# A change to a kernel

A Trainium2 kernel in Tile. Each change is traced through the code before it is run; then its result is given, and at the end why.

## The inputs

From the reference program:

~~~python
D_MODEL = 1024
BATCH = 1
SEQ = 1024
DEPTH = 2
GRID_W = 64
CTX_LEN = 256
N_HEADS_A = 4
DH_A = 64
DV_A = 2 * DH_A
WIDTH_A = N_HEADS_A * DV_A
N_HEADS_B = 4
DK_B = 64
DV_B = 64
WIDTH_BK = N_HEADS_B * DK_B
WIDTH_B = N_HEADS_B * DV_B
FN_GROUPS = 4
FN_GROUP_DIM = 64
WIDTH_C = FN_GROUPS * FN_GROUP_DIM
MIX_WIDTH = WIDTH_A + WIDTH_B + WIDTH_C
PROJ_SIZES = (WIDTH_A, WIDTH_A, WIDTH_A, WIDTH_BK, WIDTH_BK, WIDTH_BK, WIDTH_B, WIDTH_B, WIDTH_C)
PROJ_WIDTH = 3 * WIDTH_A + 3 * WIDTH_BK + 2 * WIDTH_B + WIDTH_C
D_FF = 2816
CONV_W = 3
Q_BLOCK = 128
CHUNK = 64
ROPE_BASE = 10000.0
EPS = 1e-6
kernel_name = 'hybrid_diffattn_hgrn2_fnet_convffn_dit'
_drawn_inputs = setup_inputs
def setup_inputs(seed: int = 0) -> dict:
    key = jax.random.key(seed)
    ks = jax.random.split(key, 20)
    f32 = jnp.float32
    def nrm(k, shape, s):
        return s * jax.random.normal(k, shape, f32)
    return {
        'x': nrm(ks[0], (BATCH, SEQ, D_MODEL), 1.0),
        'c': nrm(ks[1], (BATCH, D_MODEL), 1.0),
        'ctx': nrm(ks[2], (BATCH, CTX_LEN, D_MODEL), 1.0),
        'c_ctx': nrm(ks[3], (D_MODEL,), 1.0),
        'w_ada': nrm(ks[4], (DEPTH, D_MODEL, 6 * D_MODEL), 0.5 * D_MODEL ** -0.5),
        'b_ada': nrm(ks[5], (DEPTH, 6 * D_MODEL), 0.02),
        'norm1_w': 1.0 + nrm(ks[6], (DEPTH, D_MODEL), 0.05),
        'norm2_w': 1.0 + nrm(ks[7], (DEPTH, D_MODEL), 0.05),
        'w_in': nrm(ks[8], (DEPTH, D_MODEL, PROJ_WIDTH), D_MODEL ** -0.5),
        'lam_qk': nrm(ks[9], (DEPTH, 4, DH_A), 0.1),
        'subln_w': 1.0 + nrm(ks[10], (DEPTH, DV_A), 0.05),
        'lb_param': nrm(ks[11], (DEPTH, 2, WIDTH_BK), 0.5),
        'hgrn_norm_w': 1.0 + nrm(ks[12], (DEPTH, DV_B), 0.05),
        'w_fnet': nrm(ks[13], (DEPTH, WIDTH_C, WIDTH_C), WIDTH_C ** -0.5),
        'w_out': nrm(ks[14], (DEPTH, MIX_WIDTH, D_MODEL), MIX_WIDTH ** -0.5),
        'w_up': nrm(ks[15], (DEPTH, D_MODEL, 2 * D_FF), D_MODEL ** -0.5),
        'conv_w': jnp.array([0.0, 1.0, 0.0], f32)[None, :, None] + nrm(ks[16], (DEPTH, CONV_W, 2 * D_FF), 0.2),
        'conv_b': nrm(ks[17], (DEPTH, 2 * D_FF), 0.02),
        'w_down': nrm(ks[18], (DEPTH, D_FF, D_MODEL), D_FF ** -0.5),
        'final_norm_w': 1.0 + nrm(ks[19], (D_MODEL,), 0.05),
    }
def setup_inputs(seed=0):
    import zlib
    import numpy as np
    out = dict(_drawn_inputs(seed))
    spreads = {}
    factors = {'norm1_w': 2.907,
     'lam_qk': 8.0,
     'subln_w': 4.249,
     'hgrn_norm_w': 8.0,
     'conv_b': 6.539,
     'norm2_w': 4.65}
    for name, (base, spread) in spreads.items():
        noise = np.random.default_rng([zlib.crc32(name.encode()), seed]).standard_normal(out[name].shape)
        drawn = base * np.exp(spread * noise) if base else spread * noise
        out[name] = __import__('jax').numpy.asarray(drawn.astype(out[name].dtype))
    for name, factor in factors.items():
        out[name] = (out[name] * factor).astype(out[name].dtype)
    return out
~~~

## The kernel

This version passes the check below. Parts that the changes do not touch are left out, as marked.

~~~python
import math
from contextlib import ExitStack
import concourse.bass as bass
import concourse.tile as tile
from concourse import mybir
from concourse._compat import with_exitstack
F32 = mybir.dt.float32
F32R = mybir.dt.float32r
AF = mybir.ActivationFunctionType
ALU = mybir.AluOpType
AX = mybir.AxisListType
PSUM = bass.MemoryType.PSUM
P = 128
D = 1024
KD = D // P
CTX = 256
LAT = 1024
T = CTX + LAT
DEPTH = 2
NH = 4
DH = 64
CH = 64
NLEV = 7
SG = 256
EB, AHEAD, PC = 2, 1, 1
DFF = 2816
NF = DFF // P
EPS = 1e-6
LAT_CH = [(256, 512), (768, 512)]
CTX_CH = [(0, 256)]
SM = {}
_n = 0
for _l in range(DEPTH):
    for _name, _w in (("b_ada", 48), ("n1", 8), ("n2", 8), ("cw", 132), ("cb", 44), ("sub", 1), ("hg", 1), ("lb", 4)):
# ... lines 35 to 41 stand in the diff
    CST[_name] = (_n, _w)
    _n += _w
NCST = _n
ROPE_ORDER = [*range(0, 16), *range(32, 48), *range(16, 32), *range(48, 64)]
W_TILES = [*range(8), *range(12, 18), *range(20, 24)]
WT = {n: i for i, n in enumerate(W_TILES)}
def segs(chunks):
    return [(t0 + a, SG) for t0, n in chunks for a in range(0, n, SG)]
def cap(t, off, *dims):
# ... lines 51 to 57 stand in the diff
    cp = ctx.enter_context(tc.tile_pool(name="const", bufs=1))
    wp = ctx.enter_context(tc.tile_pool(name="w", bufs=3))
    dp = ctx.enter_context(tc.tile_pool(name="dram", bufs=1, space=bass.MemoryType.DRAM))
    cs = cp.tile([P, NCST], F32, name="cs")
    sm = cp.tile([P, NSM], F32, name="sm")
    DMA.dma_start(out=sm, in_=small)
    DMA.dma_start(out=cs, in_=cst)
    def C(name):
        o, w = CST[name]
        return cs[:, o:o + w]
    ident, ones, bdiag = C("id"), C("ones"), C("bd")
    eps_t = cp.tile([P, 1], F32, name="eps_t")
    V.memset(eps_t, EPS)
    one_t = cp.tile([P, 1], F32, name="one_t")
    V.memset(one_t, 1.0)
    vd = [dp.tile([3, T, 256], F32, name=f"vd{l}") for l in range(DEPTH)]
    pj = [dp.tile([NH, 2, P, T], F32, name=f"pj{l}") for l in range(DEPTH)]
    ud = [dp.tile([2, P, T], F32, name=f"ud{l}") for l in range(DEPTH)]
    mgd = [dp.tile([8, P, T], F32, name=f"mgd{l}") for l in range(DEPTH)]
    xsd = dp.tile([KD, P, T], F32, name="xsd")
    csd = dp.tile([2, D], F32, name="csd")
    mod = [[cp.tile([P, 48], F32, name=f"mod{l}_{s}") for s in range(2)] for l in range(DEPTH)]
    scl = [[cp.tile([P, 16], F32, name=f"scl{l}_{s}") for s in range(2)] for l in range(DEPTH)]
# ... lines 81 to 83 left out
    def mark(label):
        if dbg is not None:
            dbg(label)
    def modcol(l, s, part, k):
        return mod[l][s][:, part * 8 + k: part * 8 + k + 1]
    def load_w(src, n=1024):
        raw = wp.tile([P, 1024], F32, tag="wr", bufs=2, name="wr")
        DMA.dma_start(out=raw[:, :n], in_=src)
        hi = wp.tile([P, 1024], F32R, tag="wh", name="wh")
        S.copy(out=hi[:, :n], in_=raw[:, :n])
        lo = wp.tile([P, 1024], F32R, tag="wl", bufs=2, name="wl")
        G.tensor_tensor(out=lo[:, :n], in0=raw[:, :n], in1=hi[:, :n], op=ALU.subtract)
        return hi, lo
    def terms3(kw):
        first, second = [], []
        for w, c, h in kw:
            first += [(w[0][:, c:c + P], h[0]), (w[0][:, c:c + P], h[1])]
            second.append((w[1][:, c:c + P], h[0]))
        return first + second
    def ada_tiles(pool, l, s, tiles, cb, eng_of, bufs=2):
        for n in tiles:
            raw = pool.tile([P, D], F32, tag="adaw", bufs=bufs, name="adaw")
            DMA.dma_start(out=raw, in_=wada[l, n])
            for si in s:
                acc = mod[l][si][:, n:n + 1]
                junk = pool.tile([P, D], F32, tag="adaj", bufs=1, name="adaj")
                if eng_of() is V:
                    V.scalar_tensor_tensor(out=junk, in0=raw, scalar=1.0, in1=cb[si], op0=ALU.mult, op1=ALU.mult, accum_out=acc)
# ... lines 112 to 128 stand in the diff
            t = pool.tile([P, D], F32, tag=f"cb{s}", bufs=1, name="cb")
            DMA.dma_start(out=t, in_=csd[s].partition_broadcast(P))
            cb.append(t)
        return cb
# ... lines 133 to 174 stand in the diff
        last = l == DEPTH - 1
        lo = 256 if last else 0
        both = LAT_CH + CTX_CH
        qch = LAT_CH if last else both
        epool = tc.tile_pool(name=f"stage{l}", bufs=2, side="right")
        ep = epool.__enter__()
        with tc.tile_pool(name=f"psg{l}", bufs=3, space=PSUM) as psg:
            def gemm(nt, chunks, evac):
                w = load_w(win[l, nt])
                for t0, n in chunks:
                    ps = psg.tile([P, 512], F32, tag="g", name="g")
                    for i, (a, b) in enumerate(terms3([(w, k * P, hs[k]) for k in range(KD)])):
                        PE.matmul(ps[:, :n], lhsT=a, rhs=b[:, t0:t0 + n], start=(i == 0), stop=(i == 3 * KD - 1))
                    evac(ps[:, :n], t0, n)
            def gemm_v(j):
                ws = [load_w(winv[l, j, i]) for i in range(2)]
                terms = []
                for i, w in enumerate(ws):
                    for k in range(4):
                        for wi, hi in ((0, 0), (0, 1), (1, 0)):
                            terms.append((wi, hs[i * 4 + k][hi], w[wi][:, k * 256:(k + 1) * 256]))
                terms.sort(key=lambda x: x[0])
                for i in range(T // P):
                    ps = psg.tile([P, 512], F32, tag="g", name="gv")
                    for m, (_, a, b) in enumerate(terms):
                        PE.matmul(ps[:, :256], lhsT=a[:, i * P:(i + 1) * P], rhs=b, start=(m == 0), stop=(m == len(terms) - 1))
                    st = ep.tile([P, 512], F32, tag="st", name="st")
                    S.copy(out=st[:, :256], in_=ps[:, :256])
                    DMA.dma_start(out=vd[l][j, i * P:(i + 1) * P, :], in_=st[:, :256])
            def spill(dst):
                def f(ps, t0, n):
                    st = ep.tile([P, 512], F32, tag="st", name="st")
                    S.copy(out=st[:, :n], in_=ps)
                    DMA.dma_start(out=dst[:, t0:t0 + n], in_=st[:, :n])
# ... lines 209 to 212 left out
            with tc.tile_pool(name=f"psx{l}", bufs=5, space=PSUM) as psx:
                with tc.tile_pool(name=f"hgrn{l}", bufs=1, side="right") as gp:
                    mark("hgrn0")
                    hgrn_pair(l, 0, gp, psx, gemm, gemm_v, both, qch)
                    mark("fill0")
                    head(0)
                    head(1)
                    mark("hgrn1")
# ... lines 221 to 226 left out
                zpools = [tc.tile_pool(name=f"za{l}", bufs=1, side="right")]
                zps = [zpools[0].__enter__()]
                rpool = tc.tile_pool(name=f"rope{l}", bufs=2, side="right")
# ... lines 230 to 237 left out
                def late(h):
# ... lines 239 to 241 left out
                    for isq in range(2):
                        for t0, n in (qch if isq else CTX_CH + LAT_CH):
                            cs_ = slice(t0, t0 + n)
                            raw = rpp.tile([P, 512], F32, tag="raw", bufs=1, name="raw")
                            DMA.dma_start(out=raw[:, :n], in_=pj[l][h, isq, :, cs_])
                            if t0 >= CTX:
                                rp = rpp.tile([P, 2, 512], F32, tag="rp", bufs=1, name="rp")
                                DMA.dma_start(out=rp, in_=rope[:, :, t0 - CTX:t0 - CTX + n])
                                rot = rpp.tile([P, 512], F32, tag="rot", bufs=1, name="rot")
                                for b in range(4):
                                    DMA.dma_start(out=rot[b * 32:b * 32 + 32, :], in_=pj[l][h, isq, (b ^ 1) * 32:(b ^ 1) * 32 + 32, cs_])
                                V.tensor_tensor(out=raw, in0=raw, in1=rp[:, 0, :], op=ALU.mult)
                                G.tensor_tensor(out=rot, in0=rot, in1=rp[:, 1, :], op=ALU.mult)
                                V.tensor_tensor(out=raw, in0=raw, in1=rot, op=ALU.add)
                            hi = rpp.tile([P, 512], F32R, tag="hi", bufs=1, name="hi")
                            lw = rpp.tile([P, 512], F32R, tag="lw", bufs=1, name="lw")
                            scale = DH ** -0.5 if isq else 1.0
                            S.activation(out=hi[:, :n], in_=raw[:, :n], func=AF.Copy, scale=scale)
                            V.scalar_tensor_tensor(out=lw[:, :n], in0=raw[:, :n], scalar=scale, in1=hi[:, :n], op0=ALU.mult, op1=ALU.subtract)
                            for c in range(2):
                                r, ro = rows[c], rows[1 - c]
                                to = [(zq, r, hi), (zq, ro, hi), (zl, r, lw)] if isq else [(zk, r, hi), (zk, ro, lw)]
                                for z, rr, part in to:
                                    DMA.dma_start(out=z[rr, c, cs_].bitcast(F32), in_=part[r, :n].bitcast(F32))
                    return zk, zq, zl
                mark("fnet")
                with tc.tile_pool(name=f"fnet{l}", bufs=1, side="right") as fp:
                    fnet(l, fp, psx, not last)
                    mark("fill2")
                    ztiles(0)
                    zs = [late(0)]
                    head(3)
                    gemm_v(1)
                hpool.__exit__(None, None, None)
        zpools.append(tc.tile_pool(name=f"zb{l}", bufs=1, side="right"))
        zps.append(zpools[1].__enter__())
        ztiles(1)
        MA = (4, 5, 6)
        with tc.tile_pool(name=f"mga{l}", bufs=len(MA), side="left") as mga:
            with tc.tile_pool(name=f"att{l}", bufs=2, side="left") as ap, tc.tile_pool(name=f"psa{l}", bufs=2, space=PSUM) as pst:
                mark("att")
                attention(l, ap, zs, lambda h: zs.append(late(h)), pst)
                mark("mga")
                ms = load_merge(l, MA, mga, last)
            zpools[1].__exit__(None, None, None)
            rpool.__exit__(None, None, None)
            zpools[0].__exit__(None, None, None)
            epool.__exit__(None, None, None)
            xpool = tc.tile_pool(name=f"x{l + 1}", bufs=1, side="right")
            xp = xpool.__enter__()
# ... lines 292 to 304 stand in the diff
            mh = mgp.tile([P, T], F32R, tag="mh", name="mh")
            ml = mgp.tile([P, T], F32R, tag="ml", name="ml")
            for t0, n in LAT_CH + ([] if last else CTX_CH):
                raw = mgp.tile([P, 512], F32, tag="mraw", bufs=2, name="mraw")
                DMA.dma_start(out=raw[:, :n], in_=mgd[l][k, :, t0:t0 + n])
                S.copy(out=mh[:, t0:t0 + n], in_=raw[:, :n])
# ... lines 311 to 317 stand in the diff
            w = load_w(wout[l, d])
            for t0, n in LAT_CH + ([] if last else CTX_CH):
                ps = psg.tile([P, 512], F32, tag="g", name="g")
                for i, (a, b) in enumerate(terms3([(w, k * P, m) for k, m in ms])):
# ... lines 322 to 327 stand in the diff
        S.activation(out=w[:, :n], in_=w[:, :n], func=AF.Exp, scale=-1.0)
        S.activation(out=w[:, :n], in_=w[:, :n], func=AF.Ln, bias=one_t)
        g = gp.tile([P, 512], F32, tag="g", bufs=2, name="g")
        V.scalar_tensor_tensor(out=g[:, :n], in0=ps, scalar=0.0, in1=w[:, :n], op0=ALU.min, op1=ALU.subtract)
        if want_m:
            V.scalar_tensor_tensor(out=w[:, :n], in0=ps, scalar=0.0, in1=w[:, :n], op0=ALU.max, op1=ALU.add)
        return g, w
    def hgrn_pair(l, p, gp, psx, gemm, gemm_v, both, qch):
        last = l == DEPTH - 1
        NCK = T // CH
        kk = gp.tile([P, 2, T], F32, tag="kk", name="kk")
        uw = gp.tile([P, 2, T], F32, tag="uw", name="uw")
        tb = gp.tile([P, 2, NCK], F32, tag="tb", name="tb")
        q = gp.tile([P, T], F32, tag="q", name="q")
        vt = gp.tile([P, T // P, P], F32, tag="vt", name="vt")
        ds = gp.tile([P, 2, NCK, CH], F32, tag="ds", name="ds")
        def zev(d):
            def f(ps, t0, n):
                g, m = logsig(gp, ps, n, True)
                if last:
                    i = d * 2 + p
                    a, l1, l1a = (lbt[:, j, i:i + 1] for j in range(3))
                    S.activation(out=kk[:, d, t0:t0 + n], in_=m[:, :n], func=AF.Exp, scale=-1.0, bias=l1)
                    S.activation(out=m[:, :n], in_=g[:, :n], func=AF.Abs, bias=l1a)
                    S.activation(out=m[:, :n], in_=m[:, :n], func=AF.Exp, scale=-1.0)
                    S.activation(out=m[:, :n], in_=m[:, :n], func=AF.Ln, bias=one_t)
                    V.tensor_scalar(out=g[:, :n], in0=g[:, :n], scalar1=l1, scalar2=a, op0=ALU.add, op1=ALU.max)
                    V.tensor_tensor(out=g[:, :n], in0=g[:, :n], in1=m[:, :n], op=ALU.add)
                else:
                    S.activation(out=kk[:, d, t0:t0 + n], in_=m[:, :n], func=AF.Exp, scale=-1.0)
                V.tensor_tensor_scan(out=uw[:, d, t0:t0 + n], data0=C("rst")[:, :n], data1=g[:, :n], initial=0.0,
                                     op0=ALU.mult, op1=ALU.add)
                c0, nk = t0 // CH, n // CH
                V.tensor_copy(out=tb[:, d, c0:c0 + nk], in_=uw[:, d, t0:t0 + n].rearrange("p (c t) -> p c t", t=CH)[:, :, CH - 1])
                if d == 1:
                    V.tensor_tensor(out=uw[:, 1, t0:t0 + n], in0=uw[:, 1, t0:t0 + n], in1=g[:, :n], op=ALU.subtract)
            return f
        def qev(ps, t0, n):
            S.copy(out=q[:, t0:t0 + n], in_=ps)
        def gev(ps, t0, n):
            g, _ = logsig(gp, ps, n, False)
            S.activation(out=g[:, :n], in_=g[:, :n], func=AF.Exp)
            V.tensor_tensor(out=g[:, :n], in0=ps, in1=g[:, :n], op=ALU.mult)
            DMA.dma_start(out=mgd[l][4 + p, :, t0:t0 + n], in_=g[:, :n])
# ... lines 372 to 379 left out
        for t0, n in segs(both):
            g0, ng = t0 // P, n // P
            kt = gp.tile([P, 2, SG], F32, tag="A", bufs=2, name="kt")
# ... lines 383 to 409 left out
        S.activation(out=dec, in_=tb, func=AF.Exp)
# ... lines 411 to 416 left out
        before = [{orders[d][i]: orders[d][i - 1] for i in range(1, NCK)} for d in range(2)]
# ... lines 418 to 420 left out
        for t0, n in segs(qch):
            g0, ng, c0, nk = t0 // P, n // P, t0 // CH, n // CH
            e2 = gp.tile([P, 2, SG], F32, tag="A", bufs=2, name="e2")
# ... lines 424 to 434 left out
            for lev in range(NLEV):
                A = gp.tile([P, SG], F32, tag=f"LA{lev}", bufs=1, name="LA")
# ... lines 437 to 471 left out
            for g in range(ng):
                for j in range(2):
                    c = c0 + 2 * g + j
                    ops = psx.tile([P, CH], F32, tag="x", name="ops")
                    for h in range(2):
                        r = slice(h * 64, h * 64 + 64)
                        todo = [d for d in range(2) if c in before[d]]
# ... lines 479 to 485 left out
            sq = gp.tile([P, SG], F32, tag="sq", bufs=1, name="sq")
# ... lines 487 to 498 left out
    def fnet(l, fp, psx, with_ctx):
        wf = fp.tile([P, 2, 256], F32, name="wf")
        DMA.dma_start(out=wf, in_=wfn[l])
        cm = fp.tile([P, 2, 2, P], F32, name="cm")
        DMA.dma_start(out=cm, in_=chm)
        alt = fp.tile([P, 512], F32, name="alt")
        DMA.dma_start(out=alt, in_=dft[2, 0, :, 0, :])
        for t0, L, s in ranges(with_ctx):
# ... lines 507 to 513 left out
            for i in range(2):
# ... lines 515 to 524 left out
                for lt in range(0, nl, 2):
                    n2 = min(2, nl - lt)
# ... lines 527 to 562 left out
    def attention(l, ap, zs, more, pst):
        last = l == DEPTH - 1
# ... lines 565 to 609 left out
        def values(h, qt, nk, mx, es_):
# ... lines 611 to 614 left out
            if qt % 3 == PC:
                G.tensor_scalar(out=es_[1][:, :nk], in0=es_[1][:, :nk], scalar1=mx[:, 2:3], scalar2=None, op0=ALU.mult)
                G.tensor_tensor(out=es_[0][:, :nk], in0=es_[0][:, :nk], in1=es_[1][:, :nk], op=ALU.add)
            else:
                V.scalar_tensor_tensor(out=es_[0][:, :nk], in0=es_[1][:, :nk], scalar=mx[:, 2:3], in1=es_[0][:, :nk], op0=ALU.mult, op1=ALU.add)
            at = ap.tile([P, 10, P], F32, tag="at", name="at")
            for b in range(0, nk // P, 4):
                nb = min(4, nk // P - b)
                tp = pst.tile([P, 512], F32, tag="t", name="tp")
                for j in range(nb):
                    PE.transpose(tp[:, j * P:(j + 1) * P], es_[0][:, (b + j) * P:(b + j + 1) * P], ident)
                S.copy(out=at[:, b:b + nb, :], in_=tp[:, :nb * P].rearrange("p (j v) -> p j v", v=P))
            op = pst.tile([P, P], F32, tag="t", name="op")
            for j in range(nk // P):
                PE.matmul(op, lhsT=at[:, j, :], rhs=vt[:, j, :], start=(j == 0), stop=(j == nk // P - 1))
            V.tensor_copy(out=oh[:, qt, :], in_=op)
            jk = ap.tile([P, P], F32, tag="jk", name="jk")
            S.activation(out=jk, in_=op, func=AF.Square, accum_out=st[:, 2, qt:qt + 1])
# ... lines 633 to 637 left out
        def finish():
            h, qt, a = pend.pop(0)
            values(h, qt, *a)
            if qt == qts[-1]:
                post(h)
        for h, qt in work:
            if qt == qts[0]:
                mark(f"att{h}")
            pend.append((h, qt, scores(h, qt)))
            if h + 1 < NH and qt == qts[2]:
                prep(h + 1)
            if len(pend) > AHEAD:
                finish()
        while pend:
            finish()
    def gemm_t(psp, terms, with_ctx, evac):
        pl = psp.tile([P, 1024], F32, tag="gl", bufs=3, name="gl")
        nt = len(terms)
        for i, (t0, n) in enumerate(LAT_CH):
            for j, (a, b) in enumerate(terms):
                PE.matmul(pl[:, i * 512:i * 512 + n], lhsT=a, rhs=b[:, t0:t0 + n], start=(j == 0), stop=(j == nt - 1))
        pc = None
        if with_ctx:
            pc = psp.tile([P, 256], F32, tag="gc", bufs=2, name="gc")
            for j, (a, b) in enumerate(terms):
                PE.matmul(pc, lhsT=a, rhs=b[:, 0:256], start=(j == 0), stop=(j == nt - 1))
# ... lines 664 to 673 stand in the diff
                terms = terms3([(w, k * P, hs[k]) for k in range(KD)])
                cv = fp.tile([P, T], F32, tag="cv", bufs=3, name="cv")
                def tap(j):
                    return sm[:, cw + nt * 3 + j:cw + nt * 3 + j + 1]
                def ev(ps, t0, n, s):
                    S.activation(out=cv[:, t0:t0 + n], in_=ps, func=AF.Identity, scale=tap(1), bias=sm[:, cb + nt:cb + nt + 1])
                    V.scalar_tensor_tensor(out=cv[:, t0 + 1:t0 + n], in0=ps[:, 0:n - 1], scalar=tap(0), in1=cv[:, t0 + 1:t0 + n], op0=ALU.mult, op1=ALU.add)
                    V.scalar_tensor_tensor(out=cv[:, t0:t0 + n - 1], in0=ps[:, 1:n], scalar=tap(2), in1=cv[:, t0:t0 + n - 1], op0=ALU.mult, op1=ALU.add)
                gemm_t(psp, terms, not last, ev)
                return cv
            def up(f):
                g = conv(f)
                silu = S.activation(out=g[:, lo:], in_=g[:, lo:], func=AF.Silu)
                if f == NF - 1:
                    with tc.issue_after(silu.ins):
                        S.preload_act_table_set("natural_log_exp_and_others")
                v = conv(NF + f)
                V.tensor_tensor(out=v[:, lo:], in0=g[:, lo:], in1=v[:, lo:], op=ALU.mult)
                ah = fp.tile([P, T], F32R, tag="ah", bufs=PART + 1, name="ah")
                al = fp.tile([P, T], F32R, tag="al", bufs=PART + 1, name="al")
# ... lines 694 to 700 stand in the diff
                    def ev(ps, t0, n, s, d=d):
# ... lines 702 to 733 stand in the diff
        V.tensor_tensor(out=lt, in0=lq[:, :, 0:4:2, :], in1=lq[:, :, 1:4:2, :], op=ALU.mult)
        ls = pre.tile([P, DEPTH, 2], F32, tag="ls", name="ls")
        V.tensor_reduce(out=ls, in_=lt, axis=AX.X, op=ALU.add)
        S.activation(out=ls, in_=ls, func=AF.Exp)
        for l in range(DEPTH):
            li = 0.8 - 0.6 * math.exp(-0.3 * l)
            V.tensor_tensor(out=nlam[:, l:l + 1], in0=ls[:, l, 1:2], in1=ls[:, l, 0:1], op=ALU.subtract)
            V.tensor_scalar(out=nlam[:, l:l + 1], in0=nlam[:, l:l + 1], scalar1=-li, scalar2=None, op0=ALU.add)
            V.tensor_scalar(out=subw[:, l:l + 1], in0=sm[:, SM["sub", l]:SM["sub", l] + 1], scalar1=1.0 - li, scalar2=None, op0=ALU.mult)
        x0, x1 = (sm[:, SM["lb", i]:SM["lb", i] + 4] for i in range(2))
        lw = pre.tile([P, 3, 4], F32, tag="lw", name="lw")
        V.tensor_tensor(out=lw[:, 0, :], in0=x0, in1=x1, op=ALU.max)
        V.tensor_tensor(out=lw[:, 1, :], in0=x0, in1=lw[:, 0, :], op=ALU.subtract)
        V.tensor_tensor(out=lw[:, 2, :], in0=x1, in1=lw[:, 0, :], op=ALU.subtract)
        lx = pre.tile([P, 3, 4], F32, tag="lx", name="lx")
        S.activation(out=lx[:, 1:3, :], in_=lw[:, 1:3, :], func=AF.Exp)
        V.tensor_tensor(out=lx[:, 0, :], in0=lx[:, 1, :], in1=lx[:, 2, :], op=ALU.add)
        S.activation(out=lx[:, 0, :], in_=lx[:, 0, :], func=AF.Ln)
# ... lines 752 to 757 stand in the diff
            ada_tiles(pre, ll, (0, 1), tiles, cb, eng)
# ... lines 759 to 808 stand in the diff
    def put(name, a):
        o, w = CST[name]
        cst[:, o:o + w] = a
    put("id", np.eye(P))
    put("ones", 1.0)
    bd = np.kron(np.eye(2), np.ones((64, 64)))
    put("bd", bd)
    s = np.arange(P) % CH
    t = np.arange(CH)
    mk = np.zeros((P, NLEV, CH))
    for lev in range(NLEV - 1):
        m = 1 << lev
        mk[:, lev] = (s[:, None] // (2 * m) == t[None] // (2 * m)) & (s[:, None] // m != t[None] // m)
    mk[:, NLEV - 1] = s[:, None] == t[None]
    put("mask", mk.reshape(P, -1))
    put("rst", (np.arange(512) % CH != 0)[None])
    half = DH // 2
    inv = (10000.0 ** (-np.arange(0, half, 2, dtype=np.float64) / half)).astype(f32)
    pos_r = np.repeat(np.arange(LAT // 64), 64).astype(f32)
    pos_c = np.tile(np.arange(64), LAT // 64).astype(f32)
    ar, ac = pos_r[:, None] * inv, pos_c[:, None] * inv
    ang = np.concatenate([ar, ar, ac, ac], axis=-1).astype(np.float64)
    sgn = np.where(np.arange(DH) % 32 < 16, -1.0, 1.0)
    rope = np.stack([np.cos(ang).T, (np.sin(ang) * sgn).T], axis=1)
    rope = rope[ROPE_ORDER]
    rope = np.concatenate([rope, rope], axis=0).astype(f32)
    dft = np.zeros((3, 2, P, 4, 512), f32)
    for si, L in enumerate((LAT, CTX)):
        H = L // 2
        ij = (np.arange(H)[:, None] * np.arange(H)[None]) % L
        for a, f in enumerate((np.cos, np.sin)):
            m = f(2 * np.pi * ij / L)
            dft[a, si, :, :H // P, :H] = m.reshape(H // P, P, H).transpose(1, 0, 2)
    dft[2, 0, :, 0:2, :] = np.where(np.arange(1024) % 2 == 0, 1.0, -1.0).reshape(1, 2, 512)
    ij = (np.arange(64)[:, None] * np.arange(64)[None]) % 64
    chm = np.zeros((P, 2, 2, P), f32)
    for si, L in enumerate((LAT, CTX)):
        for a, f in enumerate((np.cos, np.sin)):
            chm[:, si, a] = np.kron(np.eye(2), f(2 * np.pi * ij / 64)) / math.sqrt(64 * L)
    return cst, rope, dft, chm
def _layout(np, i):
    A = np.ascontiguousarray
    i = {k: np.asarray(v) for k, v in i.items()}
    def wt(w):
        l, k, n = w.shape
        return A(w.reshape(l, k // P, P, n // P, P).transpose(0, 3, 2, 1, 4)).reshape(l, n // P, P, k)
    def cols(v):
        return v.reshape(-1, P).T
    xt = np.concatenate([i["ctx"][0], i["x"][0]], axis=0).T.reshape(KD, P, T)
    small = np.zeros((P, NSM), np.float32)
    for l in range(DEPTH):
        def put(name, a):
            small[:, SM[name, l]:SM[name, l] + a.shape[1]] = a
        put("b_ada", cols(i["b_ada"][l]))
        put("n1", cols(i["norm1_w"][l]))
        put("n2", cols(i["norm2_w"][l]))
        put("cw", i["conv_w"][l].reshape(3, 44, P).transpose(2, 1, 0).reshape(P, 132))
        put("cb", cols(i["conv_b"][l]))
        put("sub", i["subln_w"][l].reshape(P, 1))
# ... lines 868 to 873 stand in the diff
    return {
# ... lines 875 to 880 stand in the diff
        "wout": wt(i["w_out"]),
        "wup": wt(i["w_up"]),
        "wdown": A(i["w_down"].reshape(DEPTH, NF, P, D)),
        "wfn": A(i["w_fnet"].reshape(DEPTH, 2, P, 256).transpose(0, 2, 1, 3)),
        "small": small,
        "lam4": A(np.broadcast_to(i["lam_qk"][None], (P, DEPTH, 4, DH))),
        "cst": cst, "rope": rope, "dft": dft, "chm": chm,
    }
def kernel(**inputs):
    import numpy as _np
    import concourse.bacc as _bacc
    import concourse.tile as _tile
    from concourse import mybir as _mybir
    from concourse.bass_utils import run_bass_kernel_spmd as _run
    nc = _bacc.Bacc("TRN2", target_bir_lowering=False, num_devices=1)
    arrays = _layout(_np, inputs)
    args = {k: nc.dram_tensor(k, a.shape, _mybir.dt.from_np(a.dtype), kind="ExternalInput").ap() for k, a in arrays.items()}
    args["out"] = nc.dram_tensor("out", (KD, P, LAT), _mybir.dt.float32, kind="ExternalOutput").ap()
    with _tile.TileContext(nc, schedule_with_timeline_sim=True) as tc:
        backbone(tc, **args)
    r = _run(nc, [arrays], core_ids=[0])
    o = r.results[0]["out"]
    return _np.ascontiguousarray(o.reshape(D, LAT).T).reshape(1, LAT, D)
~~~

## The check

Each version is built for the chip and then run in the instruction-level simulator with its race detector on. The run must end, and the outputs must be finite and agree with the reference within bounds. A version can fail by a data race, a semaphore race, a deadlock, NaN or inf, wrong values, a read of memory that it has not written, or a refusal by the build. The simulator fills memory that was never written with NaN and refuses most reads of bytes that still belong to an earlier tile. Tile gives a tile its slot at its first write; tiles of one tag take their slots in the order in which the code first writes them, while other ready work may be reordered; a deadlock over slots is found when the kernel is built. The race detector takes semaphore waits and drains, with what follows from them, as order. Queue order serves between TensorE's matmuls and transposes, except in the row-tile case below; on another engine it does not order a compute instruction's write after an earlier compute instruction's read, whatever the distance. It also counts as data races, when nothing orders them, two engines on one PSUM bank and 32-partition quadrant, reads included; two matmuls from different row tiles of one tiling mode into one bank and quadrant; and two Pool instructions in which different Q7 cores both read or both write the same 16 partitions, the cores being counted from each operand's start partition. A wait on an engine's compute instruction covers its earlier compute instructions. Most reads of SBUF or PSUM bytes last written under another tensor's name are refused, padding included.

## Change 1, to the kernel above

~~~diff
--- before.py
+++ after.py
@@ -35,7 +35,8 @@
         SM[_name, _l] = _n
         _n += _w
 SM["fin"] = _n
-NSM = _n + 8
+SM["c"] = _n + 8
+NSM = _n + 24
 CST = {}
 _n = 0
 for _name, _w in (("id", 128), ("ones", 128), ("bd", 128), ("mask", NLEV * CH), ("rst", 512)):
@@ -51,7 +52,7 @@
     a = t[:, :] if len(t.shape) == 2 else t
     return bass.AP(a.tensor, a.offset + off, [list(a.ap[0])] + [list(d) for d in dims])
 @with_exitstack
-def backbone(ctx: ExitStack, tc: tile.TileContext, xt, cvec, wada, win, winv, wout, wup, wdown, wfn,
+def backbone(ctx: ExitStack, tc: tile.TileContext, xt, cvec, wada, wada0, win, winv, wout, wup, wdown, wfn,
              small, lam4, cst, rope, dft, chm, out, dbg=None):
     nc = tc.nc
     V, S, G, PE, DMA = nc.vector, nc.scalar, nc.gpsimd, nc.tensor, nc.sync
@@ -112,17 +113,28 @@
                 else:
                     G.tensor_tensor(out=junk, in0=raw, in1=cb[si], op=ALU.mult)
                     S.activation(out=junk, in_=junk, func=AF.Copy, accum_out=acc)
-    def silu_c(pool):
-        cb = []
-        for s in range(2):
-            t = pool.tile([P, D], F32, tag=f"cb{s}", bufs=1, name="cb")
-            DMA.dma_start(out=t, in_=cvec[s].partition_broadcast(P))
-            silu = S.activation(out=t, in_=t, func=AF.Silu)
-            DMA.dma_start(out=csd[s], in_=t[0:1, :])
-            cb.append(t)
+    def ada_start(pool, psp):
+        row = pool.tile([2, D], F32, tag="crow", bufs=1, name="crow")
+        DMA.dma_start(out=row, in_=cvec)
+        S.activation(out=row, in_=row, func=AF.Silu)
+        DMA.dma_start(out=csd, in_=row)
+        ct = pool.tile([P, KD, 2], F32, tag="ct", bufs=1, name="ct")
+        silu = S.activation(out=ct, in_=sm[:, SM["c"]:SM["c"] + 16].rearrange("p (k s) -> p k s", s=2), func=AF.Silu)
         with tc.issue_after(silu.ins):
             S.preload_act_table_set("natural_log_exp_and_others")
-        return cb
+        for i in range(12):
+            n0 = (i // 2) * 2 + (i % 2) * 8 if i < 8 else 2 * i
+            w = pool.tile([P, KD, 256], F32, tag="adaw", bufs=3, name="adaw")
+            DMA.dma_start(out=w, in_=wada0[i])
+            ps = psp.tile([P, 2, 2], F32, tag="ada", bufs=2, name="adap")
+            for j in range(2):
+                for k in range(KD):
+                    PE.matmul(ps[:, j, :], lhsT=w[:, k, j * P:(j + 1) * P], rhs=ct[:, k, :], start=(k == 0), stop=(k == KD - 1))
+            o = SM["b_ada", 0] + n0
+            for s in range(2):
+                V.tensor_tensor(out=mod[0][s][:, n0:n0 + 2], in0=ps[:, :, s], in1=sm[:, o:o + 2], op=ALU.add)
+                if i < 8 and i % 2:
+                    mod_scale(0, s, 0, n0 - 8, n0 - 6)
     def load_c(pool, n):
         cb = []
         for s in range(n):
@@ -133,42 +145,58 @@
     def mod_bias(l, s, n0, n1):
         o = SM["b_ada", l]
         V.tensor_tensor(out=mod[l][s][:, n0:n1], in0=mod[l][s][:, n0:n1], in1=sm[:, o + n0:o + n1], op=ALU.add)
-    def mod_scale(l, s, which):
+    def mod_scale(l, s, which, k0=0, k1=KD):
         o = SM["n1" if which == 0 else "n2", l]
         part = 1 if which == 0 else 4
-        V.scalar_tensor_tensor(out=scl[l][s][:, which * 8:which * 8 + 8], in0=mod[l][s][:, part * 8:part * 8 + 8],
-                               scalar=1.0, in1=sm[:, o:o + 8], op0=ALU.add, op1=ALU.mult)
+        V.scalar_tensor_tensor(out=scl[l][s][:, which * 8 + k0:which * 8 + k1], in0=mod[l][s][:, part * 8 + k0:part * 8 + k1],
+                               scalar=1.0, in1=sm[:, o + k0:o + k1], op0=ALU.add, op1=ALU.mult)
     def ranges(with_ctx):
         return [(256, 1024, 0)] + ([(0, 256, 1)] if with_ctx else [])
-    def rstd_of(xs, with_ctx, np_, psp, src_psum_tags=("gl", "gc"), nbuf=(3, 2)):
-        lo = 0 if with_ctx else 256
-        pl = psp.tile([P, 1024], F32, tag=src_psum_tags[0], bufs=nbuf[0], name="ssl")
-        pc = psp.tile([P, 256], F32, tag=src_psum_tags[1], bufs=nbuf[1], name="ssc") if with_ctx else None
-        for k in range(KD):
-            sq = np_.tile([P, T], F32, tag="sq", bufs=2, name="sq")
-            S.activation(out=sq[:, lo:], in_=xs[k][:, lo:], func=AF.Square)
+    class Rstd:
+        def __init__(self, with_ctx, acc, tmp):
+            self.lo = 0 if with_ctx else CTX
+            self.with_ctx, self.acc, self.tmp, self.n = with_ctx, acc, tmp, 0
+        def add(self, x, chunks=None):
+            r = slice(self.lo, T)
+            if self.n == 0:
+                S.activation(out=self.acc[:, r], in_=x[:, r], func=AF.Square)
+            else:
+                sq = self.tmp()
+                S.activation(out=sq[:, r], in_=x[:, r], func=AF.Square)
+                V.tensor_tensor(out=self.acc[:, r], in0=self.acc[:, r], in1=sq[:, r], op=ALU.add)
+            self.n += 1
+        def finish(self, psp, tags=("gl", "gc"), nbuf=(3, 2)):
+            acc = self.acc
+            pl = psp.tile([P, 1024], F32, tag=tags[0], bufs=nbuf[0], name="ssl")
             for i, (t0, n) in enumerate(LAT_CH):
-                PE.matmul(pl[:, i * 512:i * 512 + n], lhsT=ones, rhs=sq[:, t0:t0 + n], start=(k == 0), stop=(k == KD - 1))
-            if with_ctx:
-                PE.matmul(pc, lhsT=ones, rhs=sq[:, 0:256], start=(k == 0), stop=(k == KD - 1))
-        rs = np_.tile([P, T], F32, tag="rs", bufs=1, name="rs")
-        for t0, n, s in ranges(with_ctx):
-            S.activation(out=rs[:, t0:t0 + n], in_=(pl if s == 0 else pc), func=AF.Ln, scale=1.0 / D, bias=eps_t)
-            S.activation(out=rs[:, t0:t0 + n], in_=rs[:, t0:t0 + n], func=AF.Exp, scale=-0.5)
-        return rs
-    def modulated(xs, rs, l, which, with_ctx, np_, hp):
-        lo = 0 if with_ctx else 256
+                PE.matmul(pl[:, i * 512:i * 512 + n], lhsT=ones, rhs=acc[:, t0:t0 + n], start=True, stop=True)
+            if self.with_ctx:
+                pc = psp.tile([P, 256], F32, tag=tags[1], bufs=nbuf[1], name="ssc")
+                PE.matmul(pc, lhsT=ones, rhs=acc[:, 0:256], start=True, stop=True)
+            for t0, n, s in ranges(self.with_ctx):
+                S.activation(out=acc[:, t0:t0 + n], in_=(pl if s == 0 else pc), func=AF.Ln, scale=1.0 / D, bias=eps_t)
+                S.activation(out=acc[:, t0:t0 + n], in_=acc[:, t0:t0 + n], func=AF.Exp, scale=-0.5)
+            return acc
+    def modulated(xs, rs, l, which, with_ctx, tmp, hp):
+        lo = 0 if with_ctx else CTX
         hs = []
         for k in range(KD):
-            t = np_.tile([P, T], F32, tag="t", bufs=2, name="t")
-            V.tensor_tensor(out=t[:, lo:], in0=xs[k][:, lo:], in1=rs[:, lo:], op=ALU.mult)
-            for t0, n, s in ranges(with_ctx):
-                S.activation(out=t[:, t0:t0 + n], in_=t[:, t0:t0 + n], func=AF.Identity, scale=scl[l][s][:, which * 8 + k:which * 8 + k + 1],
-                             bias=modcol(l, s, 0 if which == 0 else 3, k))
+            t = tmp()
             hh = hp.tile([P, T], F32R, tag=f"hh{k}", name="hh")
             hl = hp.tile([P, T], F32R, tag=f"hl{k}", name="hl")
-            S.copy(out=hh[:, lo:], in_=t[:, lo:])
-            (V if k % 2 == 0 else G).tensor_tensor(out=hl[:, lo:], in0=t[:, lo:], in1=hh[:, lo:], op=ALU.subtract)
+            for t0, n, s in ranges(with_ctx):
+                r = slice(t0, t0 + n)
+                bias = modcol(l, s, 0 if which == 0 else 3, k)
+                V.scalar_tensor_tensor(out=t[:, r], in0=xs[k][:, r], scalar=scl[l][s][:, which * 8 + k:which * 8 + k + 1], in1=rs[:, r],
+                                       op0=ALU.mult, op1=ALU.mult)
+                if k % 2 == 0:
+                    S.activation(out=hh[:, r], in_=t[:, r], func=AF.Identity, bias=bias)
+                    V.scalar_tensor_tensor(out=hl[:, r], in0=t[:, r], scalar=bias, in1=hh[:, r], op0=ALU.add, op1=ALU.subtract)
+                else:
+                    S.activation(out=t[:, r], in_=t[:, r], func=AF.Identity, bias=bias)
+            if k % 2:
+                S.copy(out=hh[:, lo:], in_=t[:, lo:])
+                G.tensor_tensor(out=hl[:, lo:], in0=t[:, lo:], in1=hh[:, lo:], op=ALU.subtract)
             hs.append((hh, hl))
         return hs
     def mixers(l, hs, hpool, xsrc, ada):
@@ -292,13 +320,16 @@
             xs = [xp.tile([P, T], F32, tag=f"x{k}", name="xs") for k in range(KD)]
             mark("wout")
             MB = (7, 0, 1, 2, 3)
-            with tc.tile_pool(name=f"mgb{l}", bufs=len(MB), side="left") as mgb, tc.tile_pool(name=f"psw{l}", bufs=6, space=PSUM) as psg:
+            npool = tc.tile_pool(name=f"ns{l}", bufs=1, side="right")
+            np_ = npool.__enter__()
+            norm = Rstd(not last, np_.tile([P, T], F32, tag="acc", name="acc"), lambda: np_.tile([P, T], F32, tag="sq", bufs=2, name="sq"))
+            with tc.tile_pool(name=f"mgb{l}", bufs=len(MB), side="left") as mgb, tc.tile_pool(name=f"psw{l}", bufs=8, space=PSUM) as psg:
                 with tc.tile_pool(name=f"ada{l}", bufs=1, side="left") as pre:
                     ms += load_merge(l, MB, mgb, last)
-                    wout_all(l, xs, ms, psg, xsrc, last)
+                    wout_all(l, xs, ms, psg, xsrc, last, norm)
                     mark("ada")
                     ada(pre)
-        return xs, xpool
+        return xs, xpool, norm, npool
     def load_merge(l, ks, mgp, last):
         ms = []
         for k in ks:
@@ -311,7 +342,7 @@
                 G.tensor_tensor(out=ml[:, t0:t0 + n], in0=raw[:, :n], in1=mh[:, t0:t0 + n], op=ALU.subtract)
             ms.append((k, (mh, ml)))
         return ms
-    def wout_all(l, xs, ms, psg, xsrc, last):
+    def wout_all(l, xs, ms, psg, xsrc, last, norm):
         lo = 256 if last else 0
         for d in range(KD):
             DMA.dma_start(out=xs[d][:, lo:], in_=xsrc[d][:, lo:])
@@ -322,6 +353,7 @@
                     PE.matmul(ps[:, :n], lhsT=a, rhs=b[:, t0:t0 + n], start=(i == 0), stop=(i == 3 * KD - 1))
                 V.scalar_tensor_tensor(out=xs[d][:, t0:t0 + n], in0=ps[:, :n], scalar=modcol(l, 0 if t0 else 1, 2, d), in1=xs[d][:, t0:t0 + n],
                                        op0=ALU.mult, op1=ALU.add)
+            norm.add(xs[d])
     def logsig(gp, ps, n, want_m):
         w = gp.tile([P, 512], F32, tag="w", bufs=2, name="w")
         S.activation(out=w[:, :n], in_=ps, func=AF.Abs)
@@ -664,10 +696,10 @@
         evac(pl, 256, 1024, 0)
         if with_ctx:
             evac(pc, 0, 256, 1)
-    def phase_c(l, xs, hs, psp, side, PART=2):
+    def phase_c(l, xs, hs, psp, fp, norm, PART=2):
         last = l == DEPTH - 1
         lo = 256 if last else 0
-        with tc.tile_pool(name=f"ffn{l}", bufs=2, side=side) as fp:
+        if True:
             cw, cb = SM["cw", l], SM["cb", l]
             def conv(nt):
                 w = load_w(wup[l, nt])
@@ -694,7 +726,7 @@
                 S.copy(out=ah[:, lo:], in_=v[:, lo:])
                 V.tensor_tensor(out=al[:, lo:], in0=v[:, lo:], in1=ah[:, lo:], op=ALU.subtract)
                 return ah, al
-            def down(fs):
+            def down(fs, end=False):
                 ws = [(load_w(wdown[l, f]), a) for f, a in fs]
                 for d in range(KD):
                     terms = terms3([(w, d * P, act) for w, act in ws])
@@ -702,32 +734,43 @@
                         V.scalar_tensor_tensor(out=xs[d][:, t0:t0 + n], in0=ps, scalar=modcol(l, s, 5, d), in1=xs[d][:, t0:t0 + n],
                                                op0=ALU.mult, op1=ALU.add)
                     gemm_t(psp, terms, not last, ev)
+                    if end:
+                        norm.add(xs[d])
             todo = []
             for f in range(NF):
                 todo.append((f, up(f)))
                 if len(todo) == PART + 1:
                     down(todo[:PART])
                     todo = todo[PART:]
-            down(todo)
+            down(todo, True)
     turn = [0]
     def eng():
         turn[0] += 1
-        return G if turn[0] % 5 in (1, 3) else V
+        return G if turn[0] % 3 == 1 else V
     xpool = tc.tile_pool(name="x0", bufs=1, side="right")
     xp = xpool.__enter__()
     xs = [xp.tile([P, T], F32, tag=f"x{k}", name="xs") for k in range(KD)]
     prepool = tc.tile_pool(name="pre0", bufs=1, side="right")
-    pre0 = prepool.__enter__()
-    cb0 = silu_c(pre0)
+    pre = prepool.__enter__()
+    pspool = tc.tile_pool(name="ps0", bufs=1, space=PSUM)
+    ps0 = pspool.__enter__()
+    n1 = tc.tile_pool(name="n1", bufs=1, side="right")
+    np_ = n1.__enter__()
+    hpool = tc.tile_pool(name="h0", bufs=1, side="left")
+    hp = hpool.__enter__()
+    mark("norm1_0")
+    def ntmp():
+        return np_.tile([P, T], F32, tag="t", bufs=2, name="t")
+    norm = Rstd(True, np_.tile([P, T], F32, tag="acc", name="acc"), ntmp)
     for k in range(KD):
         DMA.dma_start(out=xs[k], in_=xt[k])
+        norm.add(xs[k])
+    rs = norm.finish(ps0, nbuf=(1, 1))
     mark("ada_first")
-    with tc.tile_pool(name="pre", bufs=1, side="left") as pre:
-        ada_tiles(pre, 0, (0, 1), range(8, 16), cb0, eng, 8)
-        ada_tiles(pre, 0, (0, 1), range(0, 8), cb0, eng, 8)
-        for s in range(2):
-            mod_bias(0, s, 0, 16)
-            mod_scale(0, s, 0)
+    ada_start(pre, ps0)
+    mark("mod1_0")
+    hs = modulated(xs, rs, 0, 0, True, ntmp, hp)
+    if True:
         lq = pre.tile([P, DEPTH, 4, DH], F32, tag="lq", name="lq")
         DMA.dma_start(out=lq, in_=lam4)
         lt = pre.tile([P, DEPTH, 2, DH], F32, tag="lt", name="lt")
@@ -752,6 +795,8 @@
         V.tensor_tensor(out=lbt[:, 0, :], in0=lw[:, 2, :], in1=lx[:, 0, :], op=ALU.subtract)
         V.tensor_tensor(out=lbt[:, 1, :], in0=lw[:, 1, :], in1=lx[:, 0, :], op=ALU.subtract)
         V.tensor_tensor(out=lbt[:, 2, :], in0=x0, in1=x1, op=ALU.subtract)
+    for p_ in (n1, pspool, prepool, xpool):
+        p_.__exit__(None, None, None)
     def ada0(pre):
         cb = load_c(pre, 2)
         for ll, tiles in ((0, range(24, 48)), (1, range(0, 16))):
@@ -759,50 +804,49 @@
             for s in range(2):
                 mod_bias(ll, s, tiles[0], tiles[-1] + 1)
                 mod_scale(ll, s, 1 - ll)
-        ada_tiles(pre, 1, (0,), range(16, 24), cb, eng)
-        mod_bias(1, 0, 16, 24)
     def ada1(pre):
         cb = load_c(pre, 1)
-        ada_tiles(pre, 1, (0,), range(24, 48), cb, eng)
+        ada_tiles(pre, 1, (0,), range(16, 48), cb, eng)
+        mod_bias(1, 0, 16, 24)
         mod_bias(1, 0, 24, 48)
         mod_scale(1, 0, 1)
     for l in range(DEPTH):
         last = l == DEPTH - 1
-        mark(f"norm1_{l}")
-        hpool = tc.tile_pool(name=f"h{l}", bufs=1, side="left")
-        hp = hpool.__enter__()
-        with tc.tile_pool(name=f"n1{l}", bufs=1, side="right") as np_, tc.tile_pool(name=f"psn{l}", bufs=1, space=PSUM) as psn:
-            rs = rstd_of(xs, True, np_, psn, nbuf=(1, 1))
-            hs = modulated(xs, rs, l, 0, True, np_, hp)
-        if l == 0:
-            ada_tiles(pre0, 0, (0, 1), range(16, 24), cb0, eng)
-            for s in range(2):
-                mod_bias(0, s, 16, 24)
-            prepool.__exit__(None, None, None)
-        else:
+        src = [xt[k] for k in range(KD)] if l == 0 else [xsd[k] for k in range(KD)]
+        xs, xpool, norm, npool = mixers(l, hs, hpool, src, ada0 if l == 0 else ada1)
+        pspool = tc.tile_pool(name=f"psbc{l}", bufs=1, space=PSUM)
+        psp = pspool.__enter__()
+        h2pool = tc.tile_pool(name=f"h2{l}", bufs=1, side="left")
+        hp = h2pool.__enter__()
+        mark(f"norm2_{l}")
+        with tc.tile_pool(name=f"n2{l}", bufs=2, side="right") as n2:
+            rs = norm.finish(psp)
+            hs = modulated(xs, rs, l, 1, not last, lambda: n2.tile([P, T], F32, tag="t", name="t"), hp)
+        npool.__exit__(None, None, None)
+        mark(f"ffn_{l}")
+        fpool = tc.tile_pool(name=f"ffn{l}", bufs=2, side="right")
+        fp = fpool.__enter__()
+        def ftmp():
+            return fp.tile([P, T], F32, tag="cv", bufs=3, name="t")
+        norm = Rstd(not last, fp.tile([P, T], F32R, tag="ah", bufs=3, name="acc").bitcast(F32), ftmp)
+        phase_c(l, xs, hs, psp, fp, norm)
+        rs = norm.finish(psp)
+        h2pool.__exit__(None, None, None)
+        if not last:
+            mark("norm1_1")
             for k in range(KD):
                 DMA.dma_start(out=xsd[k][:, CTX:], in_=xs[k][:, CTX:])
-        xpool.__exit__(None, None, None)
-        src = [xt[k] for k in range(KD)] if l == 0 else [xsd[k] for k in range(KD)]
-        xs, xpool = mixers(l, hs, hpool, src, ada0 if l == 0 else ada1)
-        with tc.tile_pool(name=f"psbc{l}", bufs=1, space=PSUM) as psp:
-            with tc.tile_pool(name=f"h2{l}", bufs=1, side="left") as hp:
-                mark(f"norm2_{l}")
-                with tc.tile_pool(name=f"n2{l}", bufs=1, side="right") as np_:
-                    rs = rstd_of(xs, not last, np_, psp)
-                    hs = modulated(xs, rs, l, 1, not last, np_, hp)
-                mark(f"ffn_{l}")
-                phase_c(l, xs, hs, psp, "right")
-            if last:
-                mark("final")
-                with tc.tile_pool(name="fin", bufs=1, side="right") as np_:
-                    rs = rstd_of(xs, False, np_, psp)
-                    for k in range(KD):
-                        o = np_.tile([P, LAT], F32, tag="o", bufs=2, name="o")
-                        V.scalar_tensor_tensor(out=o, in0=xs[k][:, CTX:], scalar=sm[:, SM["fin"] + k:SM["fin"] + k + 1], in1=rs[:, CTX:],
-                                               op0=ALU.mult, op1=ALU.mult)
-                        DMA.dma_start(out=out[k], in_=o)
-    xpool.__exit__(None, None, None)
+            hpool = tc.tile_pool(name=f"h{l + 1}", bufs=1, side="left")
+            hs = modulated(xs, rs, l + 1, 0, True, ftmp, hpool.__enter__())
+        else:
+            mark("final")
+            for k in range(KD):
+                o = ftmp()
+                V.scalar_tensor_tensor(out=o[:, CTX:], in0=xs[k][:, CTX:], scalar=sm[:, SM["fin"] + k:SM["fin"] + k + 1], in1=rs[:, CTX:],
+                                       op0=ALU.mult, op1=ALU.mult)
+                DMA.dma_start(out=out[k], in_=o[:, CTX:])
+        for p_ in (fpool, pspool, xpool):
+            p_.__exit__(None, None, None)
 def _constants(np):
     f32 = np.float32
     cst = np.zeros((P, NCST), f32)
@@ -868,6 +912,7 @@
         put("hg", np.concatenate([i["hgrn_norm_w"][l]] * 2).reshape(P, 1))
         put("lb", i["lb_param"][l].reshape(4, P).T)
     small[:, SM["fin"]:SM["fin"] + 8] = cols(i["final_norm_w"])
+    small[:, SM["c"]:SM["c"] + 16] = np.stack([cols(i["c"][0]), cols(i["c_ctx"])], axis=-1).reshape(P, 16)
     cst, rope, dft, chm = _constants(np)
     qk = np.arange(i["w_in"].shape[2])
     qk[:1024] = (np.arange(16)[:, None] * DH + np.array(ROPE_ORDER)[None]).reshape(-1)
@@ -875,6 +920,7 @@
         "xt": A(xt),
         "cvec": A(np.stack([i["c"][0], i["c_ctx"]])),
         "wada": A(i["w_ada"].transpose(0, 2, 1)).reshape(DEPTH, 48, P, D),
+        "wada0": A(i["w_ada"][0, :, :3072].reshape(KD, P, 12, 256)[:, :, [0, 4, 1, 5, 2, 6, 3, 7, 8, 9, 10, 11]].transpose(2, 1, 0, 3)),
         "win": A(wt(i["w_in"][:, :, qk])[:, W_TILES]),
         "winv": A(np.stack([i["w_in"][:, :, c:c + 256].reshape(DEPTH, 2, 4, P, 256).transpose(0, 1, 3, 2, 4).reshape(DEPTH, 2, P, 1024)
                             for c in (1024, 1280, 2304)], axis=1)),
~~~

### Trace

1. The diff in order.
   - `SM["c"]`, `NSM = _n + 24`: 16 new columns of `sm`.
   - `backbone` takes `wada0`.
   - `silu_c` becomes `ada_start`: tags `crow`, `ct`, `adaw` (3 bufs), PSUM tag `ada` (2 bufs), writing `mod[0][s]` columns 0..23 and `scl[0]`.
   - `mod_scale` takes a column range.
   - `rstd_of` becomes class `Rstd`, with an SBUF accumulator and a single ones matmul per chunk.
   - `modulated` is reordered and takes `tmp`.
   - `mixers` opens pool `ns{l}`, `psw` goes from 6 to 8 bufs, and `wout_all` calls `norm.add`.
   - `phase_c` takes `fp` and `norm`; `down` takes `end`.
   - `eng` has a new ratio. The prologue has new pools `pre0`, `ps0`, `n1`, `h0`.
   - `ada0` loses tiles 16..23 of layer 1; `ada1` gains them.
   - The layer loop is rewritten. `_layout` adds `c` and `wada0`.

2. Are the `wada0` blocks and the columns of `mod[0]` paired? `n0 = (i // 2) * 2 + (i % 2) * 8 if i < 8 else 2 * i` gives i=0: 0, i=1: 8, i=2: 2, i=7: 14, i=8: 16, i=11: 22. The host order is `[0, 4, 1, 5, 2, 6, 3, 7, 8, 9, 10, 11]` in blocks of 256, so columns start at 0, 8, 2, ..., 14, 16, ..., 22. These match. `transpose(2, 1, 0, 3)` gives [12, P, KD, 256], the shape of `w`. At i=1 `mod_scale(0, s, 0, 0, 2)` reads `mod` columns 8..9, just written; at i=7 it covers 6..7. `ct` reads `sm[:, SM["c"]:SM["c"] + 16]`, filled by `np.stack(..., axis=-1).reshape(P, 16)`, k outer and s inner, as the rearrange expects. Width: 492 + 24 = 516 columns, so the read stays inside.

3. Does the second group in the `adap` bank damage the first? For j=0 eight matmuls run with start at k=0; then j=1 starts. The PSUM page of the Trainium skill says that such a start clears the bits of the bank and not its data. Group j=0 has ended and nothing adds to it again, so both columns survive. `V.tensor_tensor` takes one PSUM input and one SBUF input, both [P, 2], which is legal.

4. PSUM banks. Prologue: `gl` 2, `gc` 1, `ada` 2, total 5. `psw` holds 8 one-bank slots after `psa` and `psg{l}` are closed. `psbc` holds 3*2 + 2 = 8, opened after `psw` closes. All fit.

5. SBUF in the prologue, bytes per partition: `w` 28672, `x0` 40960, `h0` 81920, `n1` 15360, `pre0` 4096 + 64 + 24576 + 2048 + 1024 + about 112 = 31920, constants about 8600 (`cs` 5376, `sm` 2064, the rest small). The sum is about 207432 against about 212,800. It fits by about 5 KiB.

6. SBUF at `wout`: x 40960, `ns` 15360, `mga` 30720 + 4096, `mgb` 51200 + 4096, `ada` at most 20480, `w` 28672, constants 8600: 204184. During the FFN: 28672 + 40960 + 81920 + 46080 + 8600 = 206232. Both are below about 212,800.

7. Pool nesting. Right side: x, `ns`, `n2`; `n2` closes, then `npool`, then `ffn` opens. Left side: `h2` closes before `h{l+1}` opens. The prologue closes `n1`, `ps0`, `pre0`, `x0`, with `h0` left open for `mixers` to close. Each side is last in, first out.

8. Does the accumulator in tag `ah` block the rotation? `fp.tile(... tag="ah", bufs=3, name="acc")` is made first but first written in `norm.add` under `end`. With NF=22 and PART=2, `down` runs on (0,1) at f=2, on (18,19) at f=20, and finally on (20,21). Live `ah` tiles are then 20 and 21; the third slot is that of tile 19, already consumed. There is no cycle. `ftmp` uses `cv`, whose last tiles were consumed by `up(21)`. The view is F32 and is written and read as F32 by ScalarE, VectorE and the `ones` matmul.

9. Is `Rstd` the same sum? `add` with n=0 writes `acc`, the next seven add squares, and one matmul with `ones` sums the partitions. The range is `lo` to T, and `finish` reads only ranges that were written. In `down(todo, True)`, `gemm_t` runs both evacuations before `norm.add(xs[d])`, so the squares are of final values.

10. `modulated`: (x * scl) * rs, plus bias, equals the old form. For even k, `hl` = (t + bias) - `hh`, with `hh` written just before over the same `r`. For odd k, `t` receives the bias, then `hh` and `hl` follow. GpSimd has SBUF operands only. Tile places the waits.

11. Who writes the gate columns of layer 1? `wout_all` reads `modcol(l, 0 if t0 else 1, 2, d)`. Part 2 means columns 16 + d, so for l=1 it reads `mod[1][0][:, 16:17]` at d=0 up to `[:, 23:24]` at d=7. The earlier writer was in `ada0`, now deleted: `-        ada_tiles(pre, 1, (0,), range(16, 24), cb, eng)` and `-        mod_bias(1, 0, 16, 24)`. What remains in `ada0` is `((0, range(24, 48)), (1, range(0, 16)))`, which ends at column 15 for layer 1. `ada_start` writes only `mod[0]`.

12. Does the new writer run early enough? `ada1` now has `ada_tiles(pre, 1, (0,), range(16, 48), cb, eng)`. The call order in `mixers` is `wout_all(l, xs, ms, psg, xsrc, last, norm)`, then `mark("ada")`, then `ada(pre)`. For l=1 the eight reads of step 11 are traced before the accumulations into columns 16..23. Tile orders by the traced sequence, so the later write is held behind the read and cannot supply it.

13. Could another line fill those bytes? `mod` comes from `cp.tile([P, 48], F32, name=f"mod{l}_{s}")` with no memset printed. The const pool has bufs=1 and is opened first, so no earlier tile held the bytes. Lines 81 to 83, directly behind `scl`, are left out, as are parts of `mixers`; the printed call of `ada` is the one after `wout_all`. On the printed lines, columns 16..23 are unwritten at the first layer 1 evacuation: a [P, 1] scalar multiplying `ps` into `xs[0]`.

14. Remaining moved readers. Layer 0 `wout` reads columns 16..23 of `mod[0][0]` and `mod[0][1]`, written by `ada_start` for i=8..11. Layer 1 `norm1` reads columns 0..15 and `scl[1]` part 0, from `ada0` via `mod_scale(ll, s, 1 - ll)`. Layer 0 `norm2` and FFN read 24..47, from `ada0`. `norm2` of layer 1 reads 24..39 after `ada1`. All of these are in time, so the fault is likely confined to the gate of layer 1.

15. Weighing. Space, banks, pool nesting and slot rotation show nothing that stops the build. The read of `mod[1][0][:, 16:24]` before any write holds on every schedule, since it is an order in the traced program. If it were let through, the NaN fill would enter `xs` and the output, so NaN is the rival label. The cause, and the event met first, is the read of never-written bytes at the first `wout` evacuation of layer 1.

Verdict before the run: it reads memory that it has not written, or goes out of bounds (chance of passing: 4 in 100).

### Result

The version read memory that it had not written, or went out of bounds.

~~~text
RuntimeError: Attempt to read data for sbuf tensor mod1_0_83 (id: 12) accessed memory that's uninitialized
~~~

## Trying a fix

Steps 11 to 13 found this fault. The message's `mod1_0_83` is the tile `mod1_0`, whose gate columns 16 to 23 lost their writer in `ada0`. `ada1` runs after `wout_all`, so the repair must supply tiles and bias in `ada0`, during layer 0.

~~~diff
--- before.py
+++ after.py
@@ -805,8 +805,9 @@
                 mod_bias(ll, s, tiles[0], tiles[-1] + 1)
                 mod_scale(ll, s, 1 - ll)
+        ada_tiles(pre, 1, (0,), range(16, 24), cb, eng)
+        mod_bias(1, 0, 16, 24)
     def ada1(pre):
         cb = load_c(pre, 1)
-        ada_tiles(pre, 1, (0,), range(16, 48), cb, eng)
-        mod_bias(1, 0, 16, 24)
+        ada_tiles(pre, 1, (0,), range(24, 48), cb, eng)
         mod_bias(1, 0, 24, 48)
         mod_scale(1, 0, 1)
~~~

Columns 16 to 23 of `mod[1][0]` are now accumulated and biased in layer 0, before the layer 1 evacuations read them; `ada1` keeps 24 to 48, which is first read after it. The added tiles rotate through the tags already open in `ada0`, so no space is added. The remaining risk is a fault in the layer 1 feed-forward or final norm, code that the stopped run had not reached. The printed ranges there look written and closed in order. Chance of passing: 88 in 100.

The patched version passed the check.

The run confirms that layer 1's gate columns were the only fault the check met; the patched version was not run on a chip. The patch cures it: the real gate is computed before its first read. It gives up one part of the change, the move of these eight tiles to `ada1`. The word "must" before the patch is too strong: `mixers` could also make a call for these columns ahead of `wout_all` in layer 1.

## Why change 1 failed

The rule comes from the check: most reads of bytes that were never written are refused, and in this kernel a writer traced after the reader cannot supply them. Before the change, `ada0` protected these lines by filling the columns during layer 0.

The code settles the chip too: `ps` would be multiplied by leftover SBUF contents instead of the gate and added into `xs`, so the output would be wrong (not run).

The trace in hindsight. The forecast was right, by the right cause. Step 11 found the deleted writer and step 12 decided the case.

Step 12 is false in "the eight reads of step 11": eight columns are read, but each `d` loops over the two chunks of `LAT_CH`, so sixteen instructions read them. The order is unaffected.

Step 1 is false in calling `pre0` a new pool: the version before already opened `tc.tile_pool(name="pre0", bufs=1, side="right")` in its prologue, and the diff keeps that line, renames the variable that holds the entered pool, changes the tiles in it and moves its close. Step 9 is loose: in layer 1 `gemm_t` runs one evacuation, since `with_ctx` is false there. Neither touches the verdict.

The space totals 207432, 204184 and 206232, the 5 and 8 banks, and the 516 columns of `sm` recount correctly from their parts.

Step 13 left open whether lines 81 to 83 or unseen lines of `mixers` fill the columns; the message settles that bytes of `mod1_0` were unwritten when read. The trace named no second fault, and the patched version passed without another repair.

To carry over. When a change moves the computation of some columns of a shared tile from one place to another, list each reader of those columns per layer, and check that the new writer comes before the first of them in program order.
